# A change to a kernel

A Trainium2 kernel in Tile for eight cores. Each change is traced through the code before it is run; then its result is given, and at the end why.

## The inputs

From the reference program:

~~~python
D_MODEL = 1024
BATCH = 1
SEQ = 1024
DEPTH = 1
N_META = 16
ATTN_WIDTH = D_MODEL // 2
SSM_WIDTH = D_MODEL - ATTN_WIDTH
N_ATTN_HEADS = 4
QK_DIM = ATTN_WIDTH // N_ATTN_HEADS // 2
V_DIM = 2 * QK_DIM
ROT_DIM = QK_DIM // 4
ROPE_THETA = 500000.0
SSM_GROUP = 16
N_SSM_GROUPS = SSM_WIDTH // SSM_GROUP
SSM_STATE = 64
D_FF = -(-8 * D_MODEL // (3 * 256)) * 256
Q_BLOCK = 128
EPS = 1e-6
QK_COLS = N_ATTN_HEADS * QK_DIM
V_COLS = N_ATTN_HEADS * V_DIM
IN_COLS = 4 * QK_COLS + V_COLS + SSM_WIDTH
kernel_name = "hybrid_diffattn_s5_parallel_heads"
_first_inputs = setup_float32
_narrow_inputs = setup_float32
~~~

The reference program's inputs, by name, type and shape, before any split over the cores:

~~~text
x: bfloat16 [1, 1024, 1024]
meta: bfloat16 [16, 1024]
pre_mix_g: bfloat16 [1, 1024]
w_in: bfloat16 [1, 1024, 2048]
lambda_q1: bfloat16 [1, 64]
lambda_k1: bfloat16 [1, 64]
lambda_q2: bfloat16 [1, 64]
lambda_k2: bfloat16 [1, 64]
subln_g: bfloat16 [1, 128]
a_re: bfloat16 [1, 32, 64]
a_im: bfloat16 [1, 32, 64]
log_dt: bfloat16 [1, 32]
b_re: bfloat16 [1, 32, 64, 16]
b_im: bfloat16 [1, 32, 64, 16]
c_re: bfloat16 [1, 32, 16, 64]
c_im: bfloat16 [1, 32, 16, 64]
d_skip: bfloat16 [1, 512]
w_glu: bfloat16 [1, 512, 512]
b_glu: bfloat16 [1, 512]
ssm_out_g: bfloat16 [1, 512]
w_out: bfloat16 [1, 1024, 1024]
post_mix_g: bfloat16 [1, 1024]
pre_ffn_g: bfloat16 [1, 1024]
w_gate: bfloat16 [1, 1024, 2816]
w_up: bfloat16 [1, 1024, 2816]
w_down: bfloat16 [1, 2816, 1024]
post_ffn_g: bfloat16 [1, 1024]
~~~

## The kernel

This version passes the check below. Parts that the changes do not touch are left out, as marked.

~~~python
import math
import ml_dtypes
import numpy as np
import concourse.bass as bass
from concourse import mybir
from concourse.replica_groups import get_cc_xor_peer_info
BF = mybir.dt.bfloat16
F32 = mybir.dt.float32
ACT = mybir.ActivationFunctionType
ALU = mybir.AluOpType
AX = mybir.AxisListType
ALL8 = (("core_a", "core_b", "hbm"))
D = 1024
NM = 16
LP = 1040
EPS = 1e-6
DFF = 1408
NF = 11
NCH = 130
MAGIC = 12582912.0
NEG = -1.0e30
def input_shard_spec():
# ... lines 23 to 35 left out
def _const_a():
    c = np.zeros((128, 404), np.float32)
    c[:, 0:128] = np.eye(128)
    for n in range(64):
        c[64 + n, 128 + n] = 1.0
        c[n, 128 + 64 + n] = -1.0
    c[:, 256:385] = np.arange(1, 130)[None, :]
    c[:, 385:393] = np.arange(7, -1, -1)[None, :]
    c[:, 393:401] = np.arange(1, 9)[None, :]
    c[0:64, 401] = 1.0
    c[64:128, 401] = -1.0
    return c.astype(ml_dtypes.bfloat16)
def _const_b():
    c = np.zeros((128, 384), np.float32)
    q = np.arange(128)
    c[:, 0:128] = np.where(q[None, :] <= q[:, None], 0.0, NEG)
    c[:, 128:256] = np.where(q[:, None] <= q[None, :], 0.0, NEG)
    for i in range(8):
        for h in range(16):
            c[h, 256 + i * 16 + h] = 1.0
    return c.astype(ml_dtypes.bfloat16)
def _rope():
    pos = np.arange(LP, dtype=np.float32)
    inv = (500000.0 ** (-np.arange(0, 16, 2, dtype=np.float32) / 16)).astype(np.float32)
    ang = pos[None, :] * inv[:, None]
    cs = np.cos(ang)
    sn = np.sin(ang)
    both = np.stack([np.concatenate([cs, cs], 0), np.concatenate([-sn, sn], 0)], axis=1)
    return np.ascontiguousarray(both).astype(ml_dtypes.bfloat16)
def _selectors():
    c = np.zeros((128, 1376), np.float32)
    u = c[:, 0:480].reshape(128, 2, 240)
    y = c[:, 480:1376].reshape(128, 8, 112)
    for p in range(128):
        if p % 64 >= 32:
            u[p, (p // 16) % 2, 112 + p % 16] = 1.0
        y[p, p // 16, 48 + p % 16] = 1.0
    return c.astype(ml_dtypes.bfloat16)
def kernel(tc, ins, outs):
    nc = tc.nc
    out = outs[0]
    consts = [nc.inline_tensor(c, name=n) for n, c in (("ca_d", _const_a()), ("cb_d", _const_b()), ("rope_d", _rope()), ("sel_d", _selectors()))]
    with (
        tc.sbuf_pool(name="sb", bufs=1) as pool,
        tc.psum_pool(name="pp", bufs=1) as pp,
    ):
        _Kernel(nc, tc, ins, out, pool, pp, consts).run()
class _Kernel:
    def __init__(self, nc, tc, ins, out, pool, pp, consts):
        self.nc, self.tc, self.ins, self.out = nc, tc, ins, out
        self.pool, self.pp = pool, pp
        self.ca_d, self.cb_d, self.rope_d, self.sel_d = consts
        self.bulk = []
        self.gate = None
        self.qparts = {}
    def sb(self, shape, dt=BF, name=None, bufs=None, tag=None, keep=False):
        pool = self.pool if keep else self.cur
        kw = {}
        if bufs is not None:
            kw["bufs"] = bufs
        if tag is not None:
            kw["tag"] = tag
        return pool.tile(shape, dt, name=name, **kw)
    def bank(self):
        return self.pp.tile([128, 512], F32, name="mm", bufs=6)
    def warm(self, n, moving, bank=None):
        b = self.bank() if bank is None else bank
        for _ in range(n):
            self.nc.tensor.matmul(b[:], self.ident, moving, start=True, stop=True)
    def tbank(self):
        return self.pp.tile([128, 1024], BF, name="tp", bufs=2)
    def bulk_dma(self, out, in_):
        ins = self.nc.sync.dma_start(out=out, in_=in_)
        if self.gate is not None:
            self.tc.add_manual_dep(
                ins.ins, self.gate.ins.name,
                mybir.DependencyInfo(mybir.DependencyClass.Sync, mybir.DependencyReason.DATA),
                reason="after the attention exchange",
            )
            self.gate = None
        elif len(self.bulk) >= 2:
            self.tc.add_manual_dep(
                ins.ins, self.bulk[-2].ins.name,
                mybir.DependencyInfo(mybir.DependencyClass.Sync, mybir.DependencyReason.DATA),
                reason="few bulk loads in flight",
            )
        self.bulk.append(ins)
    def run(self):
        nc, tc, pool = self.nc, self.tc, self.pool
        sb = self.sb
        self.cur = pool
        self.ysend = sb([64, 8, 128], name="ysend")
        self.yrecv = sb([64, 8, 128], name="yrecv")
        self.osend = sb([128, 8, 128], name="osend")
        self.orecv = sb([128, 8, 128], name="orecv")
        self.h2 = sb([128, 2, 8, 128], name="h2")
        self.precv = sb([128, 1024], name="precv")
        self.fin = sb([128, 1024], name="fin")
        with tc.manual_schedule():
            group = [list(range(8))]
            with tc.sbuf_pool(name="early", bufs=1) as self.cur:
                with tc.collective(
                    replica_groups=group, shared_outs=[self.yrecv[:], self.orecv[:]], sems=2,
                ) as self.cc:
# ... lines 140 to 142 left out
                    self.glu()
            with tc.sbuf_pool(name="late", bufs=1, reuse_waits="tile") as self.cur:
                self.loads2()
                with tc.collective(
# ... lines 147 to 152 left out
    def loads(self):
        nc, ins, sb = self.nc, self.ins, self.sb
        V, P, A = nc.vector, nc.gpsimd, nc.scalar
        xs = [sb([128, 2, 1024], name="xi", bufs=4) for _ in range(4)]
        self.xs = xs
        wraw = sb([128, 8, 320], name="wraw")
# ... lines 159 to 166 left out
        A.dma_start(out=ca[:], in_=self.ca_d[:])
        self.ca = ca
        self.ident = ca[:, 0:128]
        self.swap = ca[:, 128:256]
        self.cidx = ca[:, 256:385]
# ... lines 172 to 180 left out
        A.dma_start(out=xm[:], in_=ins["meta"][:, :])
        gpre = sb([128, 8], name="gpre")
        A.dma_start(out=gpre[:], in_=ins["pre_mix_g"][0].rearrange("(k p) -> p k", p=128))
# ... lines 184 to 195 left out
        A.dma_start(out=b1[0:64], in_=ins["b_re"][0].rearrange("g p h -> p g h"))
        A.dma_start(out=b1[64:128], in_=ins["b_im"][0].rearrange("g p h -> p g h"))
# ... lines 198 to 288 left out
    def ssm_params_mm(self):
        nc, sb = self.nc, self.sb
        V = nc.vector
        dl = sb([4, 4], name="dl")
        V.tensor_scalar(dl[:], self.ident[0:4, 0:4], self.ldt[:], None, ALU.mult)
        ps = self.bank()
        id4 = self.ident[0:4, 0:4]
        for j in range(2):
            for d in range(2):
                nc.tensor.matmul(ps[d * 64:(d + 1) * 64, j * 4:j * 4 + 4], self.arow[:, j, :], id4, start=True, stop=True)
        nc.tensor.matmul(ps[:, 8:12], self.ones[0:4, :], dl[:], start=True, stop=True)
        self.pa_ps = ps
    def ssm_params_pa(self):
        sb = self.sb
        V = self.nc.vector
        pa = sb([128, 12], F32, name="pa")
        V.tensor_copy(pa[:], self.pa_ps[:, 0:12])
        self.pa = pa
        sgn = sb([128, 1], F32, name="sgn")
        V.tensor_copy(sgn[:], self.ca[:, 401:402])
        self.sgn = sgn
    def ssm_params_c_mm(self):
        nc, sb = self.nc, self.sb
        A = nc.scalar
        pb = self.bank()
        nc.tensor.matmul(pb[:, 0:64], self.swap, self.b1[:].rearrange("p a b -> p (a b)"), start=True, stop=True)
        cnr, cni = self.cn[:, 0], self.cn[:, 1]
        id64 = self.ident[0:64, 0:64]
        for o, (lo, hi) in ((64, (cnr, cnr)), (128, (cni, cni)), (192, (cnr, cni))):
            nc.tensor.matmul(pb[0:64, o:o + 64], lo, id64, start=True, stop=True)
            nc.tensor.matmul(pb[64:128, o:o + 64], hi, id64, start=True, stop=True)
        self.pb = pb
    def ssm_params_c_ev(self):
        sb = self.sb
        A = self.nc.scalar
# ... lines 324 to 334 left out
        self.cm, self.cc2, self.cs2 = cm, cc2, cs2
    def ssm_params_d(self):
        pd = self.bank()
        self.nc.tensor.matmul(pd[:, 0:4], self.rep16, self.dsk[:], start=True, stop=True)
        dcol = self.sb([128, 4], F32, name="dcol")
        self.nc.scalar.copy(dcol[:], pd[:, 0:4])
        self.dcol = dcol
    def ssm_params_a(self):
        nc, sb = self.nc, self.sb
        P = nc.gpsimd
        pa = self.pa
        are, aim = pa[:, 0:4], pa[:, 4:8]
# ... lines 347 to 358 left out
        kk = sb([128, 2, 4, 16], F32, name="kk")
        P.tensor_scalar(kk[:], turn[:], MAGIC, MAGIC, ALU.add, ALU.subtract)
        P.tensor_tensor(turn[:], turn[:], kk[:], ALU.subtract)
        den = sb([128, 4], F32, name="den")
        t4 = sb([128, 4], F32, name="t4")
# ... lines 364 to 367 left out
        self.marg, self.turn, self.are, self.aim = marg, turn, are, aim
    def ssm_params_dt(self):
        dt = self.sb([128, 4], F32, name="dt")
        self.nc.scalar.activation(dt[:], self.pa[:, 8:12], ACT.Exp)
        self.dt = dt
    def ssm_params_mag(self):
        nc, sb = self.nc, self.sb
        A = nc.scalar
        mag = sb([128, 4, 16], F32, name="mag")
        A.activation(mag[:], self.marg[:], ACT.Exp)
        self.mag = mag
    def ssm_params_act(self):
        nc, sb = self.nc, self.sb
        A = nc.scalar
        sc = sb([128, 2, 4, 16], F32, name="sc")
        A.activation(sc[:], self.turn[:], ACT.Sin, scale=6.2831845)
        self.sc = sc
    def ssm_params_a2(self):
        nc, sb = self.nc, self.sb
        P = nc.gpsimd
        V = nc.vector
        mag, turn, sc, are, aim = self.mag, self.turn, self.sc, self.are, self.aim
# ... lines 390 to 404 left out
        P.tensor_tensor(t6[:], nr[:], aim, ALU.mult)
        P.tensor_tensor(fi[:], fi[:], t6[:], ALU.subtract)
        self.fr, self.fi = fr, fi
        self.pre, self.pim = pre, pim
    def ssm_params_a2b(self, rden):
        P = self.nc.gpsimd
        P.tensor_tensor(self.fr[:], self.fr[:], rden[:], ALU.mult)
        P.tensor_tensor(self.fi[:], self.fi[:], rden[:], ALU.mult)
    def ssm_params_a3(self):
        sb = self.sb
        P = self.nc.gpsimd
# ... lines 416 to 420 left out
        bb2 = sb([128, 4, 16], F32, name="bb2")
        tb = sb([128, 4, 16], F32, name="tb")
        tb2 = sb([128, 4, 16], F32, name="tb2")
        P.tensor_tensor(bb[:], frb, b1[:], ALU.mult)
        P.tensor_tensor(tb[:], fib, b2[:], ALU.mult)
        P.tensor_tensor(bb[:], bb[:], tb[:], ALU.subtract)
        P.tensor_tensor(bb2[:], frb, b2[:], ALU.mult)
        P.tensor_tensor(tb2[:], fib, b1[:], ALU.mult)
        P.tensor_tensor(bb2[:], bb2[:], tb2[:], ALU.add)
        self.bbs = (bb, bb2)
    def ssm_params_z(self, gs):
        nc, sb = self.nc, self.sb
        P = nc.gpsimd
        mag, pre, pim = self.mag, self.pre, self.pim
        bb, bb2 = self.bbs
        Z = self.Z
        if 0 in gs:
            self.z1 = sb([128, 4, 8, 16], F32, name="z1", tag="s512", bufs=2)
            self.z2 = sb([128, 4, 8, 16], F32, name="z2", tag="s512", bufs=2)
        z1, z2 = self.z1, self.z2
        s3 = [128, 8, 16]
        for g in gs:
            P.tensor_tensor(z1[:, g], pre[:, g, 0:8].unsqueeze(2).broadcast_to(s3), bb[:, g].unsqueeze(1).broadcast_to(s3), ALU.mult)
            P.tensor_tensor(z2[:, g], pim[:, g, 0:8].unsqueeze(2).broadcast_to(s3), bb2[:, g].unsqueeze(1).broadcast_to(s3), ALU.mult)
    def ssm_params_z2a(self):
        self.nc.gpsimd.tensor_tensor(self.Z[:, :, 0:8, :], self.z1[:], self.z2[:], ALU.subtract)
    def ssm_params_z2(self):
        nc, sb = self.nc, self.sb
        P = nc.gpsimd
        mag, pre, pim = self.mag, self.pre, self.pim
        dg = sb([128, 4, 128], name="dg")
        P.tensor_tensor(
            dg[:], self.ident.unsqueeze(1).broadcast_to([128, 4, 128]),
            self.dcol[:].unsqueeze(2).broadcast_to([128, 4, 128]), ALU.mult,
        )
        self.dg = dg
        PA = sb([128, 4, 8], F32, name="PA")
        PB = sb([128, 4, 8], F32, name="PB")
        P.tensor_copy(PA[0:64], pre[0:64, :, 8:16])
        P.tensor_copy(PA[64:128], pim[64:128, :, 8:16])
        P.tensor_copy(PB[0:64], pim[0:64, :, 8:16])
        P.tensor_copy(PB[64:128], pre[64:128, :, 8:16])
        self.PA, self.PB = PA, PB
    def ssm_rot(self):
        nc, sb = self.nc, self.sb
        V, A = nc.vector, nc.scalar
        C2PI = 6.2831845
        rot = sb([128, 4, 129], F32, name="rot")
        kr = sb([128, 4, 129], F32, name="kr")
        cb = self.cidx.unsqueeze(1).broadcast_to([128, 4, 129])
        V.tensor_tensor(rot[:], self.turn[:, 0, :, 15:16].broadcast_to([128, 4, 129]), cb, ALU.mult)
        V.tensor_scalar(kr[:], rot[:], MAGIC, MAGIC, ALU.add, ALU.subtract)
        self.rot, self.kr = rot, kr
    def ssm_rot2(self):
        nc, sb = self.nc, self.sb
        V, A = nc.vector, nc.scalar
        C2PI = 6.2831845
        rot, kr = self.rot, self.kr
        V.tensor_tensor(rot[:], rot[:], kr[:], ALU.subtract)
        V.scalar_tensor_tensor(kr[:], rot[:], -1.0, rot[:], ALU.mult, ALU.max)
        rsin = sb([128, 4, 129], F32, name="rsin")
        rcos = sb([128, 4, 129], F32, name="rcos")
        A.activation(rsin[:], rot[:], ACT.Sin, scale=C2PI)
        A.activation(rcos[:], kr[:], ACT.Sin, scale=-C2PI, bias=self.halfpi[:])
        self.rsin, self.rcos = rsin, rcos
        A.copy(self.rho[:, :, 1:129], self.mag[:, :, 15:16].broadcast_to([128, 4, 128]))
    def ssm_params_e(self):
        nc, sb = self.nc, self.sb
        A = nc.scalar
        Zf = self.Z[:].rearrange("p g i h -> p g (i h)")
        E = sb([128, 4, 2, 128], name="E")
        for gp in range(2):
            pe = self.bank()
            for gg in range(2):
                g = gp * 2 + gg
                for s in range(2):
                    rhs = self.ident if s == 0 else self.swap
                    nc.tensor.matmul(pe[:, (gg * 2 + s) * 128:(gg * 2 + s + 1) * 128], Zf[:, g, 0:128], rhs, start=True, stop=True)
            A.copy(E[:, gp * 2:gp * 2 + 2].rearrange("p a b c -> p (a b c)"), pe[:])
        self.E = E
    def ssm_params_t(self):
        nc, sb = self.nc, self.sb
        A = nc.scalar
        Zf = self.Z[:].rearrange("p g i h -> p g (i h)")
        tp = self.bank()
        for g in range(4):
            nc.tensor.matmul(tp[:, g * 128:(g + 1) * 128], self.ident, self.dg[:, g], start=True, stop=False, skip_group_check=True)
            for j in range(8):
                nc.tensor.matmul(
                    tp[:, g * 128 + j * 16:g * 128 + j * 16 + 16],
                    Zf[:, g, (7 - j) * 16:(7 - j) * 16 + 128],
                    self.cm[:, g * 16:(g + 1) * 16], start=False, stop=True, skip_group_check=True,
                )
        T = sb([128, 4, 128], name="T")
        A.copy(T[:].rearrange("p a b -> p (a b)"), tp[:])
        self.T = T
    def ssm_params_c(self):
        nc, sb = self.nc, self.sb
        P = nc.gpsimd
        cim, cre, PA, PB = self.cc2, self.cs2, self.PA, self.PB
        s3 = [128, 8, 16]
        G = sb([128, 4, 8, 16], name="G")
        ga = sb([128, 4, 8, 16], F32, name="ga", tag="s512", bufs=2)
        gb = sb([128, 4, 8, 16], F32, name="gb", tag="s512", bufs=2)
        for g in range(4):
            gs = slice(g * 16, (g + 1) * 16)
            P.tensor_tensor(ga[:, g], PA[:, g].unsqueeze(2).broadcast_to(s3), cre[:, gs].unsqueeze(1).broadcast_to(s3), ALU.mult)
            P.tensor_tensor(gb[:, g], PB[:, g].unsqueeze(2).broadcast_to(s3), cim[:, gs].unsqueeze(1).broadcast_to(s3), ALU.mult)
        P.tensor_tensor(G[:], ga[:], gb[:], ALU.subtract)
        self.G = G
    def ssm_params_g2(self):
        nc, sb = self.nc, self.sb
        pg = self.bank()
        nc.tensor.matmul(pg[:], self.swap, self.G[:].rearrange("p g a b -> p (g a b)"), start=True, stop=True)
        G2 = sb([128, 4, 8, 16], name="G2")
        nc.scalar.copy(G2[:].rearrange("p g a b -> p (g a b)"), pg[:])
        self.G2 = G2
    def lam_a(self):
        nc, sb = self.nc, self.sb
        V = nc.vector
        lt = sb([1, 2, 64], F32, name="lt")
        lv = self.lam[:].rearrange("p (a b) c -> p a b c", b=2)
        nc.gpsimd.tensor_tensor(lt[:], lv[:, :, 0, :], lv[:, :, 1, :], ALU.mult)
        ls = sb([1, 2], F32, name="ls")
        lj = sb([1, 64], F32, name="lj")
        for j in range(2):
            nc.scalar.activation(lj[:], lt[:, j], ACT.Copy, accum_out=ls[:, j:j + 1])
        self.ls = ls
    def lam_b(self):
        nc, sb = self.nc, self.sb
        le = sb([1, 2], F32, name="le")
        nc.scalar.activation(le[:], self.ls[:], ACT.Exp)
        nl = sb([1, 1], F32, name="nl")
        nc.vector.scalar_tensor_tensor(nl[:], le[:, 1:2], -0.2, le[:, 0:1], ALU.add, ALU.subtract)
        self.nl = nl
    def lam_c(self):
        nc, sb = self.nc, self.sb
        pl = self.bank()
        nc.tensor.matmul(pl[:, 0:1], self.onesf[:], self.nl[:], start=True, stop=True)
        nlam = sb([128, 1], F32, name="nlam", keep=True)
        nc.vector.tensor_copy(nlam[:], pl[:, 0:1])
        self.nlam = nlam
    def early(self):
        nc, sb = self.nc, self.sb
        V, A, P = nc.vector, nc.scalar, nc.gpsimd
# ... lines 566 to 575 left out
        U = sb([128, 4, NCH], name="U")
        self.qT, self.kT, self.vt, self.U, self.ut = qT, kT, vt, U, ut
        junk = sb([128, 1024], name="junk", keep=True)
        self.junk = junk
        ssh = [sb([128, 5], F32, name="ssh", bufs=2) for _ in range(2)]
        V.memset(ssh[0][:, 4:5], 1.0)
        rh = [sb([128, 5], F32, name="rh", bufs=2) for _ in range(2)]
        rhl = [sb([128, 2, 5], name="rhl", bufs=2) for _ in range(2)]
        ssm_ = ssh[0][0:NM, 4:5]
        rm = rh[0][0:NM, 4:5]
        rml = rhl[0][0:NM, :, 4]
        Z = sb([128, 4, 15, 16], name="Z")
        V.memset(Z[:], 0.0)
        self.Z = Z
        rho = sb([128, 4, 129], F32, name="rho")
        V.memset(rho[:, :, 0:1], 0.0)
        self.rho = rho
        def xtile(i):
            return self.xs[i // 2][:, i % 2, :]
        def scaled(dst, src, n):
            V.tensor_tensor(wl[:, :, dst:dst + n], raw[:, :, src:src + n], gb.broadcast_to([128, 8, n]), ALU.mult)
        def square(i):
            A.activation(junk[:], xtile(i), ACT.Square, scale=1.0 / 32, accum_out=ssh[i // 4][:, i % 4:i % 4 + 1])
        def flip(xi, n, col, ev=True):
            tp = self.tbank()
            for k in range(8):
                nc.tensor.transpose(tp[:, k * 128:k * 128 + n], xi[:, k * 128:(k + 1) * 128], self.ident[0:n, 0:n])
            flips[col] = tp, n
            if ev:
                evac_col(col)
        flips = {}
        def evac_col(col):
            tp, n = flips[col]
            V.tensor_copy(xT[:, :, col:col + n], tp[:].rearrange("p (k c) -> p k c", c=128)[:, :, 0:n])
        def evac(i):
            evac_col(NM + i * 128)
        def flip_tile(i, ev=True):
            flip(xtile(i), 128, NM + i * 128, ev)
        def rstd_of(ss, r, w):
            P.tensor_scalar(r, ss, EPS, None, ALU.add)
            P.tensor_tensor(r, r, self.mhalf[0:r.shape[0], 0:w], ALU.pow)
        def rstd_x(h):
            n = 4 if h else 5
            rstd_of(ssh[h][:, 0:n], rh[h][:, 0:n], n)
        def split(h):
            n = 4 if h else 5
            V.tensor_copy(rhl[h][:, 0, 0:n], rh[h][:, 0:n])
            V.tensor_tensor(rhl[h][:, 1, 0:n], rh[h][:, 0:n], rhl[h][:, 0, 0:n], ALU.subtract)
        def proj_mm(ps, s, col, n):
            for k in range(8):
                nc.tensor.matmul(ps, wl[:, k, s:s + 128], xT[:, k, col:col + n], start=(k == 0), stop=(k == 7))
        def turned(p1, p2, col, n):
            t1 = sb([128, 512], name="t1", bufs=2)
            t2 = sb([128, 512], name="t2", bufs=2)
            V.tensor_tensor(t1[:, 0:n], p1, self.cos[:, col:col + n], ALU.mult)
            V.tensor_tensor(t2[:, 0:n], p2, self.sin[:, col:col + n], ALU.mult)
            V.tensor_tensor(t1[:, 0:n], t1[:, 0:n], t2[:, 0:n], ALU.add)
            return t1
        def rope(t, p2, R, col, n):
            rs = sb([128, 512], F32, name="rs", bufs=2)
            A.copy(rs[:, 0:n], R)
            V.tensor_tensor(ut[:, col:col + n], p2, rs[:, 0:n], ALU.mult)
            V.tensor_tensor(kT[0:64, col:col + n], t[64:128, 0:n], R[64:128, 0:n], ALU.mult)
            if col >= NM:
                V.tensor_tensor(qT[0:64, col - NM:col - NM + n], t[0:64, 0:n], R[0:64, 0:n], ALU.mult)
        def rows(ps, h, i, w):
            src = rhl[h][:, :, i] if w == 128 else rml
            for j in range(2):
                n = src.shape[0]
                nc.tensor.matmul(ps, src[:, j:j + 1].broadcast_to([n, 128]), self.ident[0:n, 0:n], start=(j == 0), stop=(j == 1))
        def proj_meta():
            b = self.bank()
            rows(b[:, 0:NM], None, None, NM)
            proj_mm(b[:, NM:2 * NM], 0, 0, NM)
            proj_mm(b[:, 2 * NM:3 * NM], 128, 0, NM)
            p2_ = b[:, 2 * NM:3 * NM]
            rope(turned(b[:, NM:2 * NM], p2_, 0, NM), p2_, b[:, 0:NM], 0, NM)
        def r_rows(h):
            R = self.bank()
            for i in range(4):
                rows(R[:, i * 128:(i + 1) * 128], h, i, 128)
            return R
        def p_half(h, s, warm=0):
            p = self.bank()
            self.warm(warm, self.xs[0][:, 0, 0:512], p)
            proj_mm(p[:], s, NM + h * 512, 512)
            return p
        def vproj_mm(h):
            ps = self.bank()
            self.vps = ps
            for a in range(4):
                for k in range(8):
                    c = NM + h * 512 + a * 128
                    nc.tensor.matmul(ps[:, a * 128:(a + 1) * 128], xT[:, k, c:c + 128], wl[:, k, 256:384], start=(k == 0), stop=(k == 7))
        def vproj_ev(h):
            ps = self.vps
            for a in range(4):
                A.activation(vt[:, 1 + h * 4 + a, 0:128], ps[:, a * 128:(a + 1) * 128], ACT.Copy, scale=rh[h][:, a:a + 1])
        def vproj_meta():
            ps = self.bank()
            for k in range(8):
                nc.tensor.matmul(ps[0:NM, 0:128], xT[:, k, 0:NM], wl[:, k, 256:384], start=(k == 0), stop=(k == 7))
            A.activation(vt[0:NM, 0, 0:128], ps[0:NM, 0:128], ACT.Copy, scale=rm)
        def chunked():
            uv = ut[:].rearrange("p (c j) -> p j c", j=8)
            for gp in range(2):
                pu = self.bank()
                b = 64 * gp
                for gg in range(2):
                    for j in range(8):
                        nc.tensor.matmul(
                            pu[:, gg * NCH:(gg + 1) * NCH], self.selu[b:b + 64, gg, (7 - j) * 16:(7 - j) * 16 + 128],
                            uv[b:b + 64, j, :], start=(j == 0), stop=(j == 7),
                        )
                A.copy(U[:, gp * 2:gp * 2 + 2, :], pu[:, 0:2 * NCH].rearrange("p (g c) -> p g c", c=NCH))
        flip_tile(0, ev=False)
        self.ssm_params_mm()
        self.ssm_params_pa()
        square(0)
        A.activation(junk[0:NM, :], self.xm[:], ACT.Square, scale=1.0 / 32, accum_out=ssm_)
        self.ssm_params_dt()
        evac(0)
        flip_tile(1)
        flip(self.xm[:], NM, 0)
        square(1)
        scaled(128, 8, 8)
        scaled(136, 0, 8)
        scaled(192, 72, 8)
        scaled(200, 64, 8)
        scaled(0, 0, 128)
        self.ssm_params_a()
        self.ssm_params_mag()
        square(2)
        square(3)
        self.ssm_params_act()
        rstd_x(0)
        self.ssm_params_a2()
        flip_tile(2)
        flip_tile(3)
        rden = sb([128, 4], F32, name="rden")
        V.reciprocal(rden[:], self.den[:])
        self.ssm_params_a2b(rden)
        self.ssm_params_c_mm()
        self.ssm_params_c_ev()
        self.ssm_params_a3()
        square(4)
        flip_tile(4)
        flip_tile(5)
        p1a = p_half(0, 0)
        square(5)
        square(6)
        square(7)
        self.ssm_params_z((0, 1))
        rstd_x(1)
        self.ssm_params_z((2, 3))
        self.ssm_params_z2a()
        split(0)
        scaled(160, 128, 32)
        scaled(224, 160, 32)
        self.ssm_rot()
        flip_tile(6)
        flip_tile(7)
        p2a = p_half(0, 128)
        R0 = r_rows(0)
        ta = turned(p1a[:], p2a[:], NM, 512)
        p1b = p_half(1, 0)
        rope(ta, p2a[:], R0[:], NM, 512)
        split(1)
        p2b = p_half(1, 128)
        R1 = r_rows(1)
        tb = turned(p1b[:], p2b[:], NM + 512, 512)
        proj_meta()
        rope(tb, p2b[:], R1[:], NM + 512, 512)
        scaled(256, 192, 128)
        self.ssm_params_d()
        self.ssm_params_z2()
        self.qmax_tile(0, defer=True)
        self.qmax_tile(1, defer=True)
        chunked()
        self.ssm_params_e()
        vproj_meta()
        vproj_mm(0)
        self.qmax_reduce(0)
        self.qmax_reduce(1)
        self.ssm_rot2()
        self.ssm_params_c()
        self.qmax_tile(2)
        self.qmax_tile(3)
        self.ssm_states()
        vproj_ev(0)
        self.qmax_rows(0)
        self.ssm_params_t()
        self.ssm_params_g2()
        self.ssm_scan()
        self.probs(0)
        self.probs(1)
        self.qmax_tile(4)
        self.qmax_tile(5, defer=True)
        vproj_mm(1)
        vproj_ev(1)
        self.ssm_out()
        self.qmax_reduce(5)
        self.qmax_tile(6)
        self.ssm_gelu_half(0)
        self.qmax_tile(7)
        self.ssm_gelu_half(1)
        self.ssm_send()
        self.qmax_rows(1)
        self.attend_pair(0)
        self.lam_a()
        self.lam_b()
        self.attend_pair(1)
        self.probs(2)
        self.lam_c()
        self.probs(3, {2: 4, 4: 5})
        self.attend(3)
        cc = self.cc
        inc = cc.remote_dma_broadcast_einops(self.orecv[:], self.osend[:], remote_sem=cc.sems[1], rearrange="R p S f -> S p R f")
        cc.wait_inc(cc.sems[1], inc, acquire=[self.orecv[:]])
        self.glu_z()
    def ssm_states(self):
        nc, sb = self.nc, self.sb
        V = nc.vector
        U, E = self.U, self.E
        vr = sb([128, 4, 129], F32, name="vr")
        vr2 = sb([128, 4, 129], F32, name="vr2")
        for gp in range(2):
            for s, tab, dst in ((0, self.rcos, vr), (1, self.rsin, vr2)):
                ps = self.bank()
                for gg in range(2):
                    g = gp * 2 + gg
                    nc.tensor.matmul(ps[:, gg * 129:(gg + 1) * 129], E[:, g, s, :], U[:, g, 0:129], start=True, stop=True)
                V.tensor_tensor(dst[:, gp * 2:gp * 2 + 2, :], ps[:, 0:258].rearrange("p (a b) -> p a b", b=129), tab[:, gp * 2:gp * 2 + 2, :], ALU.mult)
        self.vr, self.vr2 = vr, vr2
    def ssm_scan(self):
        nc, sb = self.nc, self.sb
        V = nc.vector
        vr, vr2 = self.vr, self.vr2
        V.tensor_tensor(vr[:], vr[:], vr2[:], ALU.add)
        w = sb([128, 4, 129], F32, name="w")
        V.tensor_tensor_scan(
            w[:].rearrange("p a b -> p (a b)"), self.rho[:].rearrange("p a b -> p (a b)"),
            vr[:].rearrange("p a b -> p (a b)"), 0.0, ALU.mult, ALU.add,
        )
        XA = sb([128, 4, 128], name="XA")
        XB = sb([128, 4, 128], name="XB")
        nc.gpsimd.tensor_tensor(XA[:], w[:, :, 1:129], self.rcos[:, :, 1:129], ALU.mult)
        V.tensor_tensor(XB[:], w[:, :, 1:129], self.rsin[:, :, 1:129], ALU.mult)
        self.XA, self.XB = XA, XB
    def ssm_out(self):
        nc, sb = self.nc, self.sb
        V, A = nc.vector, nc.scalar
        U, XA, XB = self.U, self.XA, self.XB
        yp = self.bank()
        for g in range(4):
            o = yp[:, g * 128:(g + 1) * 128]
            nc.tensor.matmul(o, self.T[:, g, :], U[:, g, 2:130], start=True, stop=False)
            nc.tensor.matmul(o, self.G[:, g].rearrange("p a b -> p (a b)"), XA[:, g, :], start=False, stop=False)
            nc.tensor.matmul(o, self.G2[:, g].rearrange("p a b -> p (a b)"), XB[:, g, :], start=False, stop=True)
        ys = sb([128, 4, 128], name="ys")
        A.copy(ys[:].rearrange("p a b -> p (a b)"), yp[:])
        self.ys = ys
    def ssm_gelu_half(self, hf):
        nc = self.nc
        ys = self.ys
        yo = self.bank()
        for j in range(8):
            ov = yo[0:64, :].rearrange("p (c j) -> p j c", j=8)[:, j, :]
            for g in range(4):
                nc.tensor.matmul(
                    ov, self.sely[:, j, (3 - g) * 16:(3 - g) * 16 + 64], ys[:, g, hf * 64:(hf + 1) * 64],
                    start=(g == 0), stop=(g == 3),
                )
        nc.scalar.activation(self.ysend[:, hf * 4:hf * 4 + 4, :].rearrange("p a b -> p (a b)"), yo[0:64, :], ACT.Gelu)
    def ssm_send(self):
        cc = self.cc
        inc = cc.remote_dma_broadcast_einops(self.yrecv[:], self.ysend[:], remote_sem=cc.sems[0], rearrange="R p S f -> S p R f")
        cc.wait_inc(cc.sems[0], inc, acquire=[self.yrecv[:]])
    def qmax_tile(self, i, defer=False):
        nc = self.nc
        qT, kT = self.qT, self.kT
        K = NM + 128 * (i + 1)
        parts = []
        for lo in range(0, K, 512):
            hi = min(K, lo + 512)
            ps = self.bank()
            dlo = max(lo, K - 128)
            diag = dlo < hi
            if diag:
                nc.tensor.matmul(
                    ps[:, dlo - lo:hi - lo], self.ident, self.mq[:, dlo - (K - 128):hi - (K - 128)],
                    start=True, stop=False, skip_group_check=True,
                )
            nc.tensor.matmul(
                ps[:, 0:hi - lo], qT[:, i * 128:(i + 1) * 128], kT[:, lo:hi],
                start=not diag, stop=True, skip_group_check=diag,
            )
            parts.append(ps[:, 0:hi - lo])
        self.qparts[i] = parts
        if not defer:
            self.qmax_reduce(i)
    def qmax_reduce(self, i):
        V = self.nc.vector
        if i % 4 == 0:
            self.negm = self.sb([128, 4], name="negm", bufs=2)
        parts = self.qparts[i]
        col = self.negm[:, i % 4:i % 4 + 1]
        if len(parts) == 1:
            V.tensor_reduce(col, parts[0], AX.X, ALU.max, negate=True)
            return
        mx = self.sb([128, 4], F32, name="mx", bufs=4)
        for c, p in enumerate(parts):
            V.tensor_reduce(mx[:, c:c + 1], p, AX.X, ALU.max)
        V.tensor_reduce(col, mx[:, 0:len(parts)], AX.X, ALU.max, negate=True)
    def qmax_rows(self, half, warm=0):
        nc = self.nc
        pm = self.bank()
        self.warm(warm, self.xs[0][:, 0, 0:512], pm)
        for t in range(4):
            nc.tensor.matmul(pm[0:1, t * 128:(t + 1) * 128], self.negm[:, t:t + 1], self.ident, start=True, stop=True)
        dst = self.qT[64:65, half * 512:(half + 1) * 512]
        if half:
            nc.vector.tensor_copy(dst, pm[0:1, :])
        else:
            nc.scalar.copy(dst, pm[0:1, :])
    def probs(self, grp, between={}):
        nc, sb = self.nc, self.sb
        A = nc.scalar
        qT, kT = self.qT, self.kT
        a, b = grp * 2, grp * 2 + 1
        q0 = grp * 256
        pt = sb([128, 8, 256], name="pt", bufs=2)
        ptm = sb([NM, 256], name="ptm", bufs=2)
        pmeta = self.bank()
        nc.tensor.matmul(pmeta[0:NM, 0:256], kT[:, 0:NM], qT[:, q0:q0 + 256], start=True, stop=True)
        A.activation(ptm[:], pmeta[0:NM, 0:256], ACT.Exp, scale=0.125)
        for j0 in range(0, b + 1, 2):
            ps = self.bank()
            for jj in range(2):
                j = j0 + jj
                kk = kT[:, NM + j * 128:NM + (j + 1) * 128]
                o = jj * 256
                if j >= a:
                    nc.tensor.matmul(ps[:, o:o + 128], self.ident, self.mk, start=True, stop=False, skip_group_check=True)
                if j < b:
                    nc.tensor.matmul(ps[:, o:o + 256], kk, qT[:, q0:q0 + 256], start=j < a, stop=True, skip_group_check=j >= a)
                else:
                    nc.tensor.matmul(ps[:, o:o + 128], kk, qT[:, q0 + 128:q0 + 256], start=False, stop=True, skip_group_check=True)
            n = 512 if j0 + 1 < b else 384
            A.activation(
                pt[:, j0:j0 + 2, :].rearrange("p a b -> p (a b)")[:, 0:n], ps[:, 0:n], ACT.Exp, scale=0.125,
            )
            if j0 in between:
                self.attend_tile(between[j0])
        if not hasattr(self, "pts"):
            self.pts = {}
        self.pts[grp] = (pt, ptm)
    def attend(self, grp):
        self.attend_tile(grp * 2)
        self.attend_tile(grp * 2 + 1)
    def attend_pair(self, grp):
        nc, sb = self.nc, self.sb
        V = nc.vector
        vt = self.vt
        pt, ptm = self.pts[grp]
        b = grp * 2 + 1
        po = self.bank()
        for t in range(2):
            i = grp * 2 + t
            o_ = po[:, t * 129:t * 129 + 129]
            nc.tensor.matmul(o_, ptm[:, t * 128:(t + 1) * 128], vt[0:NM, 0, :], start=True, stop=False)
            for j in range(i + 1):
                o = 0 if j == b else t * 128
                nc.tensor.matmul(o_, pt[:, j, o:o + 128], vt[:, 1 + j, :], start=False, stop=(j == i))
        rl = sb([128, 2], F32, name="rl2", bufs=2)
        pv = po[:, 0:258].rearrange("p (t c) -> p t c", c=129)
        V.reciprocal(rl[:], pv[:, :, 128])
        V.tensor_tensor(
            self.osend[:, grp * 2:grp * 2 + 2, :], pv[:, :, 0:128],
            rl[:].unsqueeze(2).broadcast_to([128, 2, 128]), ALU.mult,
        )
    def attend_tile(self, i, X=None):
        nc, sb = self.nc, self.sb
        V = nc.vector
# ... lines 960 to 963 left out
        po = self.bank()
        nc.tensor.matmul(po[:, 0:129], ptm[:, t * 128:(t + 1) * 128], vt[0:NM, 0, :], start=True, stop=False)
        for j in range(i + 1):
            o = 0 if j == b else t * 128
            nc.tensor.matmul(po[:, 0:129], pt[:, j, o:o + 128], vt[:, 1 + j, :], start=False, stop=(j == i))
        rl = sb([128, 1], F32, name="rl", bufs=4)
        V.reciprocal(rl[:], po[:, 128:129])
        if X is None:
            self.last_o = V.tensor_scalar(self.osend[:, i, :], po[:, 0:128], rl[:], None, ALU.mult)
        else:
            X.activation(self.osend[:, i, :], po[:, 0:128], ACT.Copy, scale=rl[:])
    def glu_z(self):
        nc, sb = self.nc, self.sb
        V, A, P = nc.vector, nc.scalar, nc.gpsimd
        yt = self.tbank()
        for s in range(8):
            nc.tensor.transpose(yt[:, s * 64:(s + 1) * 64], self.yrecv[:, s, :], self.ident[0:64, 0:64])
        zp = self.bank()
        nc.tensor.matmul(zp[:], self.ones[0:1, :], self.bg[:], start=True, stop=False)
        for s in range(8):
            nc.tensor.matmul(zp[:], self.yrecv[:, s, :], self.wglu[:, s, :], start=False, stop=(s == 7))
        th = sb([128, 512], F32, name="th")
        A.activation(th[:], zp[:], ACT.Tanh, scale=0.5)
# ... lines 987 to 995 left out
    def glu(self):
        nc, sb = self.nc, self.sb
        V, A, P = nc.vector, nc.scalar, nc.gpsimd
# ... lines 999 to 1004 left out
        for k in range(4):
            nc.tensor.transpose(tp[:, k * 128:(k + 1) * 128], yn[:, k * 128:(k + 1) * 128], self.ident)
        self.warm(4, self.wo[:, 0, 0:512])
        ynT = sb([128, 4, 128], name="ynT", keep=True)
# ... lines 1009 to 1013 left out
    def heads(self):
        sb = self.sb
        V, A = self.nc.vector, self.nc.scalar
        ov = self.orecv[:].rearrange("p (h b) v -> p h b v", b=2)
        od = sb([128, 4, 128], F32, name="od", keep=True)
        so = sb([128, 4], F32, name="so", keep=True)
        for j in range(2):
            c = slice(j * 2, j * 2 + 2)
            V.scalar_tensor_tensor(od[:, c], ov[:, c, 1, :], self.nlam[:], ov[:, c, 0, :], ALU.mult, ALU.add)
            for k in range(j * 2, j * 2 + 2):
                A.activation(self.junk[:, k * 128:(k + 1) * 128], od[:, k], ACT.Square, scale=128 ** -0.5, accum_out=so[:, k:k + 1])
        self.od, self.so = od, so
    def mix(self):
        nc, sb = self.nc, self.sb
        V, A, P = nc.vector, nc.scalar, nc.gpsimd
# ... lines 1029 to 1031 left out
        def from_y(ks):
            for k in ks:
                for hf in range(2):
                    nc.tensor.matmul(ms[hf][:], self.ynT[:, k - 4, :], self.wo[:, k, hf * 512:(hf + 1) * 512], start=(k == 4), stop=False)
        from_y((4, 5))
        wb = self.bank()
        od, so = self.od, self.so
        on = sb([128, 4, 128], name="on")
# ... lines 1040 to 1043 left out
        for j in range(2):
# ... lines 1045 to 1047 left out
            for k in range(j * 2, j * 2 + 2):
                nc.tensor.transpose(tp[:, k * 128:(k + 1) * 128], on[:, k, :], self.ident)
            o_, i_ = onT[:, c].rearrange("p a b -> p (a b)"), tp[:, j * 256:j * 256 + 256]
            if j:
# ... lines 1052 to 1055 left out
        for hf, ks in ((0, (0, 1)), (1, (0, 1)), (0, (2, 3)), (1, (2, 3))):
            for k in ks:
                nc.tensor.matmul(ms[hf][:], onT[:, k, :], self.wo[:, k, hf * 512:(hf + 1) * 512], start=False, stop=(k == 3))
        self.warm(6, self.wo[:, 0, 0:512], wb)
        hres = sb([128, 1024], F32, name="hres")
# ... lines 1061 to 1072 left out
        for hf in range(2):
            for k in range(hf * 4, hf * 4 + 4):
                nc.tensor.transpose(tp[:, k * 128:(k + 1) * 128], hn[:, k * 128:(k + 1) * 128], self.ident)
            V.tensor_tensor(
                self.h2[:, 0, hf * 4:hf * 4 + 4], tp[:, hf * 512:hf * 512 + 512].rearrange("p (k c) -> p k c", c=128),
# ... lines 1078 to 1081 left out
    def rstd2(self, s, name):
        r = self.sb([128, 1], F32, name="r2" + name)
        self.nc.scalar.activation(r[:], s[:, 1:2], ACT.Sqrt, bias=s[:, 2:3])
        self.nc.vector.reciprocal(r[:], r[:])
        return r
    def sq_half(self, src, s, hf):
        A = self.nc.scalar
        A.activation(self.junk[:, hf * 512:hf * 512 + 512], src, ACT.Square, scale=1.0 / 32, accum_out=s[:, hf:hf + 1])
        if hf == 0:
            A.activation(s[:, 2:3], s[:, 0:1], ACT.Identity, bias=self.epsc[:])
    def residual(self, banks, gain, base, out, mg, name):
        nc = self.nc
        V, A = nc.vector, nc.scalar
        s = self.sb([128, 3], F32, name="s2" + name)
        for hf in range(2):
            c = slice(hf * 512, hf * 512 + 512)
            self.sq_half(banks[hf][:], s, hf)
            V.tensor_tensor(mg[:, c], banks[hf][:], gain[:, c], ALU.mult)
        r = self.rstd2(s, name)
        for hf in range(2):
            c = slice(hf * 512, hf * 512 + 512)
            V.scalar_tensor_tensor(out[:, c], mg[:, c], r[:], base[:, c], ALU.mult, ALU.add)
    def pair_send(self, dst, src, sem):
        tc, cc = self.tc, self.cc
        for arm in tc.SwitchCoreId([mybir.EngineType.Pool], n=256):
            peer = get_cc_xor_peer_info(arm.logical % 128, 1, node_id_4=arm.node_id_4)
            cc.remote_dma(
                dst, src, remote_sem=sem, pid=peer.peer_pid,
                routing_id=peer.peer_routing_id, dma_engine_mask=peer.peer_dma_mask,
            )
            cc.wait_inc(sem, bin(peer.peer_dma_mask).count("1"), acquire=[dst])
    def ffn(self):
        nc, sb = self.nc, self.sb
        V, A, P = nc.vector, nc.scalar, nc.gpsimd
        f = sb([128, NF, 2, 128], name="f")
        h2 = self.h2
        NOWN = 6
        banks = {}
        def gate_up(t, s):
            if t not in banks:
                banks[t] = self.bank()
            bv = banks[t][:].rearrange("p (w s c) -> p w s c", w=2, s=2)
            for j, w in enumerate((self.wg, self.wu)):
                for k in range(8):
                    o = bv[:, j] if s is None else bv[:, j, s]
                    mv = h2[:, :, k, :] if s is None else h2[:, s, k, :]
                    nc.tensor.matmul(o, w[:, k, t * 128:(t + 1) * 128], mv, start=(k == 0), stop=(k == 7))
        def act(t):
            b = banks[t]
            g = sb([128, 256], name="g", bufs=3)
            A.activation(g[:], b[:, 0:256], ACT.Silu)
            V.tensor_tensor(f[:, t].rearrange("p a b -> p (a b)"), b[:, 256:512], g[:], ALU.mult)
# ... lines 1134 to 1143 left out
        for hf in range(2):
# ... lines 1145 to 1148 left out
            self.pair_send(self.precv[:, c], self.psend[:, c], self.cc.sems[(1, 6)[hf]])
        pm = [self.bank(), self.bank()]
        for hf in range(2):
            for t in range(NF):
                nc.tensor.matmul(pm[hf][:], f[:, t, 0, :], self.wd[:, t, hf * 512:(hf + 1) * 512], start=(t == 0), stop=False)
            nc.tensor.matmul(pm[hf][:], self.ident, self.precv[:, hf * 512:(hf + 1) * 512], start=False, stop=True)
        ft = sb([128, 1024], F32, name="ft")
        self.residual(pm, self.p2g, self.hres, self.fin, ft, "f")
    def finish(self):
        nc, tc, cc = self.nc, self.tc, self.cc
        gath = self.gath
        NP = 4
        W = 1024 // NP
# ... lines 1162 to 1186 left out
~~~

## The check

Each version is built for the chip and then run in the instruction-level simulator with its race detector on. The run must end, and the outputs must be finite and agree with the reference within bounds. A version can fail by a data race, a semaphore race, a deadlock, NaN or inf, wrong values, a read of memory that it has not written, or a refusal by the build. The simulator fills memory that was never written with NaN and refuses most reads of bytes that still belong to an earlier tile. Tile gives a tile its slot at its first write; tiles of one tag take their slots in the order in which the code first writes them, while other ready work may be reordered; a deadlock over slots is found when the kernel is built.

## Change 1, to the kernel above

~~~diff
--- before.py
+++ after.py
@@ -88,6 +88,7 @@
         self.bulk = []
         self.gate = None
         self.qparts = {}
+        self.negms = {}
     def sb(self, shape, dt=BF, name=None, bufs=None, tag=None, keep=False):
         pool = self.pool if keep else self.cur
         kw = {}
@@ -473,11 +474,11 @@
         self.rot, self.kr = rot, kr
     def ssm_rot2(self):
         nc, sb = self.nc, self.sb
-        V, A = nc.vector, nc.scalar
+        A = nc.scalar
         C2PI = 6.2831845
         rot, kr = self.rot, self.kr
-        V.tensor_tensor(rot[:], rot[:], kr[:], ALU.subtract)
-        V.scalar_tensor_tensor(kr[:], rot[:], -1.0, rot[:], ALU.mult, ALU.max)
+        nc.gpsimd.tensor_tensor(rot[:], rot[:], kr[:], ALU.subtract)
+        A.activation(kr[:], rot[:], ACT.Abs)
         rsin = sb([128, 4, 129], F32, name="rsin")
         rcos = sb([128, 4, 129], F32, name="rcos")
         A.activation(rsin[:], rot[:], ACT.Sin, scale=C2PI)
@@ -624,10 +625,12 @@
         def proj_mm(ps, s, col, n):
             for k in range(8):
                 nc.tensor.matmul(ps, wl[:, k, s:s + 128], xT[:, k, col:col + n], start=(k == 0), stop=(k == 7))
-        def turned(p1, p2, col, n):
+        def turned(p1, p2, col, n, mid=None):
             t1 = sb([128, 512], name="t1", bufs=2)
             t2 = sb([128, 512], name="t2", bufs=2)
             V.tensor_tensor(t1[:, 0:n], p1, self.cos[:, col:col + n], ALU.mult)
+            if mid is not None:
+                mid()
             V.tensor_tensor(t2[:, 0:n], p2, self.sin[:, col:col + n], ALU.mult)
             V.tensor_tensor(t1[:, 0:n], t1[:, 0:n], t2[:, 0:n], ALU.add)
             return t1
@@ -688,14 +691,14 @@
                             uv[b:b + 64, j, :], start=(j == 0), stop=(j == 7),
                         )
                 A.copy(U[:, gp * 2:gp * 2 + 2, :], pu[:, 0:2 * NCH].rearrange("p (g c) -> p g c", c=NCH))
-        flip_tile(0, ev=False)
+        flip_tile(0)
+        flip_tile(1, ev=False)
         self.ssm_params_mm()
         self.ssm_params_pa()
         square(0)
         A.activation(junk[0:NM, :], self.xm[:], ACT.Square, scale=1.0 / 32, accum_out=ssm_)
         self.ssm_params_dt()
-        evac(0)
-        flip_tile(1)
+        evac(1)
         flip(self.xm[:], NM, 0)
         square(1)
         scaled(128, 8, 8)
@@ -727,8 +730,6 @@
         square(7)
         self.ssm_params_z((0, 1))
         rstd_x(1)
-        self.ssm_params_z((2, 3))
-        self.ssm_params_z2a()
         split(0)
         scaled(160, 128, 32)
         scaled(224, 160, 32)
@@ -740,52 +741,52 @@
         ta = turned(p1a[:], p2a[:], NM, 512)
         p1b = p_half(1, 0)
         rope(ta, p2a[:], R0[:], NM, 512)
+        self.ssm_rot2()
+        self.ssm_params_z((2, 3))
+        self.ssm_params_z2a()
         split(1)
+        self.ssm_params_d()
         p2b = p_half(1, 128)
         R1 = r_rows(1)
-        tb = turned(p1b[:], p2b[:], NM + 512, 512)
+        tb = turned(p1b[:], p2b[:], NM + 512, 512, mid=lambda: scaled(256, 192, 128))
         proj_meta()
+        self.ssm_params_z2()
+        vproj_mm(0)
         rope(tb, p2b[:], R1[:], NM + 512, 512)
-        scaled(256, 192, 128)
-        self.ssm_params_d()
-        self.ssm_params_z2()
-        self.qmax_tile(0, defer=True)
-        self.qmax_tile(1, defer=True)
+        vproj_ev(0)
+        self.qmax_tile(0)
+        self.qmax_tile(1)
+        self.ssm_params_e()
         chunked()
-        self.ssm_params_e()
+        self.qmax_tile(2)
+        self.ssm_params_c()
+        self.ssm_states()
+        self.qmax_tile(3, defer=True)
         vproj_meta()
-        vproj_mm(0)
-        self.qmax_reduce(0)
-        self.qmax_reduce(1)
-        self.ssm_rot2()
-        self.ssm_params_c()
-        self.qmax_tile(2)
-        self.qmax_tile(3)
-        self.ssm_states()
-        vproj_ev(0)
+        self.ssm_params_t()
+        self.qmax_tile(4, defer=True)
+        self.ssm_scan()
+        self.lam_a()
+        self.qmax_reduce(3)
+        self.qmax_reduce(4)
+        self.ssm_params_g2()
         self.qmax_rows(0)
-        self.ssm_params_t()
-        self.ssm_params_g2()
-        self.ssm_scan()
+        self.ssm_out()
+        vproj_mm(1)
+        self.ssm_gelu_half(0)
+        self.qmax_tile(5)
+        self.ssm_gelu_half(1)
+        self.ssm_send()
+        vproj_ev(1)
+        self.qmax_tile(6)
+        self.qmax_tile(7)
         self.probs(0)
         self.probs(1)
-        self.qmax_tile(4)
-        self.qmax_tile(5, defer=True)
-        vproj_mm(1)
-        vproj_ev(1)
-        self.ssm_out()
-        self.qmax_reduce(5)
-        self.qmax_tile(6)
-        self.ssm_gelu_half(0)
-        self.qmax_tile(7)
-        self.ssm_gelu_half(1)
-        self.ssm_send()
+        self.lam_b()
         self.qmax_rows(1)
         self.attend_pair(0)
-        self.lam_a()
-        self.lam_b()
+        self.probs(2)
         self.attend_pair(1)
-        self.probs(2)
         self.lam_c()
         self.probs(3, {2: 4, 4: 5})
         self.attend(3)
@@ -877,9 +878,9 @@
     def qmax_reduce(self, i):
         V = self.nc.vector
         if i % 4 == 0:
-            self.negm = self.sb([128, 4], name="negm", bufs=2)
+            self.negms[i // 4] = self.sb([128, 4], name="negm", bufs=2)
         parts = self.qparts[i]
-        col = self.negm[:, i % 4:i % 4 + 1]
+        col = self.negms[i // 4][:, i % 4:i % 4 + 1]
         if len(parts) == 1:
             V.tensor_reduce(col, parts[0], AX.X, ALU.max, negate=True)
             return
@@ -892,7 +893,7 @@
         pm = self.bank()
         self.warm(warm, self.xs[0][:, 0, 0:512], pm)
         for t in range(4):
-            nc.tensor.matmul(pm[0:1, t * 128:(t + 1) * 128], self.negm[:, t:t + 1], self.ident, start=True, stop=True)
+            nc.tensor.matmul(pm[0:1, t * 128:(t + 1) * 128], self.negms[half][:, t:t + 1], self.ident, start=True, stop=True)
         dst = self.qT[64:65, half * 512:(half + 1) * 512]
         if half:
             nc.vector.tensor_copy(dst, pm[0:1, :])
~~~

### Trace

1. Hunks in diff order:
 - `__init__`: adds dict `self.negms`.
 - `ssm_rot2`: the subtract on `rot` moves to `nc.gpsimd`; `kr` is written by `A.activation(kr[:], rot[:], ACT.Abs)`. Tiles `rot`, `kr`, [128,4,129] F32.
 - `turned`: optional `mid()` between the `t1` and `t2` multiplies.
 - Head of `early`: `flip_tile(0)` evacuates at once, `flip_tile(1, ev=False)` with a later `evac(1)`; tag `tp`, 2 slots.
 - Middle and tail of `early`: `ssm_params_z((2, 3))`, `ssm_params_z2a`, `ssm_rot2`, `ssm_params_d`, `vproj`, `qmax`, `probs`, `lam` and `ssm` calls are reordered; tag `mm` (6 banks), `pt`/`ptm`/`negm` (2 slots), `s512` (2).
 - `qmax_reduce`, `qmax_rows`: `negm` is looked up by half.

2. `tp` slots. flip 0 takes slot 0 and is evacuated inside `flip` (`if ev: evac_col(col)`). flip 1 takes slot 1. `evac(1)` looks up column 16+128=144, which `flip_tile(1)` stored by `flips[col] = tp, n`. It precedes `flip(self.xm[:], NM, 0)`, the third tile, which reuses flip 0's slot, already read. At most two are live.

3. `ssm_rot2`: are the operands legal and written? `rot` and `kr` are SBUF F32, so GpSimd may read them, since neither lies in PSUM. `ssm_rot` writes both, after `ssm_params_a` set `turn`; it is called before `p2a`, and `ssm_rot2` comes after `rope(ta...)`. Abs on ScalarE gives max(-x, x) exactly; the Trainium skill lists abs among the cheap functions in every table set. `kr` is read by the subtract, then overwritten by Abs, which also reads the new `rot`; Tile tracks that dependency. `mag` exists (`ssm_params_mag`), and `rho` had its column 0 memset. No name `V` remains in the body. GpSimd neighbours: `rstd_x(1)` before, z work on groups 2 and 3 after; each core stays on its own partitions for all of these.

4. z work. `z1`, `z2` are created under `if 0 in gs` in the `(0, 1)` call; `(2, 3)` fills the rest, and `ssm_params_z2a` then reads all four groups. First reader of `Z` rows 0..7 is `ssm_params_e`, later. `ga`, `gb` share `s512` with `z1`, `z2`: their last read is in `z2a`, before `ssm_params_c`. `ssm_params_d` now precedes `ssm_params_z2`, which needs `dcol`; `PA`, `PB` precede `ssm_params_c`. Closed in both directions.

5. `mid`. The lambda writes `wl[:, :, 256:384]` on VectorE between `t1` and `t2` of `tb`. Could VectorE wait on something the tensor queue issues after it? The `t1` multiply needs p1b, `t2` needs p2b; both matmul groups read `wl` columns 0..255 and are written before `turned` in the code. `vproj_mm(0)`, the first reader of 256..383, is written after. No cycle. The `t1`/`t2` order remains ta, tb, meta; the meta tile takes ta's slot after `rope(ta...)`.

6. `mm` banks, numbered in printed call order from `ssm_params_mm` (1). Banks allocated in omitted lines cannot be counted.
 - 1 pa_ps, read at once; 2 pb (its evacuation is partly left out).
 - 3 p1a, 4 p2a, 5 R0. `turned` ends 3. 6 p1b. `rope` ends 4 and 5.
 - 7 pd, copied at once. 8 p2b, 9 R1; live 6, 8, 9. `turned` ends 6. 10 meta; 11 `vps`; live 8, 9, 11. `rope(tb)` ends 8 and 9; `vproj_ev(0)` ends 11.
 - 12 and 13 qmax 0, 1 (K=144, 272, one bank each), reduced at once. 14, 15 E. 16, 17 chunked. 18 qmax 2 (K=400). 19 to 22 states, each read by a VectorE multiply before the next.
 - 23, 24 qmax 3 deferred (K=528: 512+16). 25 vproj_meta, 26 T. 27, 28 qmax 4 deferred (K=656). Live: 23, 24, 27, 28, four of six.

7. Can the deferral wedge the slots? Even with strict rotation, 27 follows 21 and 28 follows 22, both read in `ssm_states`. 29 (`ssm_params_g2`) follows 23; `qmax_reduce(3)` reads 23 and 24 before it in the code, and `qmax_reduce(4)` reads 27, 28. 30 is the rows bank. 31 yp, 32 `vps` for half 1, 33 gelu, 34 and 35 qmax 5, 36 gelu. 37 and 38 are qmax 6, with 38 following 32, which `vproj_ev(1)` has read just before. 39 to 41 are qmax 7 (K=1040, three parts; `mx` has four columns). Beyond that each probs bank is read by its own Exp. Live never exceeds six under either rotation or a free pool.

8. Engine crossings around the scan. GpSimd order: `ssm_params_c`, XA, then the lam_a multiply; ScalarE's lam_a copies wait for GpSimd, which waits for VectorE's scan, which waits for states. VectorE reaches the scan before the two reductions, and PE's qmax 4 does not need lam_a. The chain only points backwards in the code.

9. `negm`. Tile 4's reduction now runs before `qmax_rows(0)`; would half 0 read the wrong tile? `negms[0]` was filled by i=0,1,2,3 and `negms[1]` is created at i=4, in the second of two slots. `qmax_rows(0)` uses `self.negms[half]`, so index 0. Tiles 4,5,6,7 of half 1 are all reduced before `qmax_rows(1)`. The old single `self.negm` would have been wrong here; the dict closes it.

10. Row 64 of `qT`. qmax must read columns before that row changes: tiles 0..3 (columns 0..511) all issue before `qmax_rows(0)`, tiles 4..7 (512..1023) before `qmax_rows(1)`. `probs(0)`, `probs(1)` follow rows 0; `probs(2)`, `probs(3)` follow rows 1. The initial value of row 64 lies in omitted lines, untouched.

11. Probs slots. `probs(2)` takes pt(0)'s slot, released by `attend_pair(0)` just before; `probs(3)` takes pt(1)'s, released by `attend_pair(1)`. Whether `probs(2)` ahead of `attend_pair(0)` would wedge is not traced here; it does not stand ahead of it. `vt` rows 1..4 and the meta row come from `vproj_ev(0)` and `vproj_meta`; rows 5..8 from `vproj_ev(1)`, which precedes every attend call.

12. Remaining producers: `U` (`chunked`) and `E` precede `ssm_states`; `ut` has all three ropes before `chunked`; `T`, `G`, `G2`, XA, XB precede `ssm_out`. `lam_a`, `lam_b`, `lam_c` keep their order. `ssm_send` still follows both gelu halves, with the same `cc.sems[0]` and buffers, identically on every core. `self.vps` is consumed before it is rebound: ev(0) before mm(1). No tile is added, so space is unchanged.

13. Weighing: no unordered access, early read or slot cycle turns up in the printed lines. The riskiest new access is the half-0 read of `negm` after half 1's tile exists, closed by `self.negms[half][:, t:t + 1]`; next is the four-bank hold by qmax 3 and 4, closed by `self.qmax_reduce(3)` ahead of `self.ssm_params_g2()`. The forecast is a pass, with residual doubt for omitted lines.

Verdict before the run: it passes the check (chance of passing: 88 in 100).

### Result

The version passed the check.

## Why change 1 passed

A near version read memory that it had not written, or went out of bounds:

~~~text
concourse.bass_interp.WorkerFailure: Worker process crashed during simulation: 1 (exit code 1), 2 (exit code 1), 3 (exit code 1), 4 (exit code 1), 5 (exit code 1), 6 (exit code 1), 7 (exit code 1), 8 (exit code 1)
Worker 1 raised RuntimeError: Attempt to read data for sbuf tensor negm_766 (id: 125) accessed memory that's uninitialized
(The other workers' errors are in this exception's `raised`, and on stderr.)
~~~

From that version to this one:

~~~diff
--- before.py
+++ after.py
@@ -89,4 +89,5 @@
         self.gate = None
         self.qparts = {}
+        self.negms = {}
     def sb(self, shape, dt=BF, name=None, bufs=None, tag=None, keep=False):
         pool = self.pool if keep else self.cur
@@ -878,7 +879,7 @@
         V = self.nc.vector
         if i % 4 == 0:
-            self.negm = self.sb([128, 4], name="negm", bufs=2)
+            self.negms[i // 4] = self.sb([128, 4], name="negm", bufs=2)
         parts = self.qparts[i]
-        col = self.negm[:, i % 4:i % 4 + 1]
+        col = self.negms[i // 4][:, i % 4:i % 4 + 1]
         if len(parts) == 1:
             V.tensor_reduce(col, parts[0], AX.X, ALU.max, negate=True)
@@ -893,5 +894,5 @@
         self.warm(warm, self.xs[0][:, 0, 0:512], pm)
         for t in range(4):
-            nc.tensor.matmul(pm[0:1, t * 128:(t + 1) * 128], self.negm[:, t:t + 1], self.ident, start=True, stop=True)
+            nc.tensor.matmul(pm[0:1, t * 128:(t + 1) * 128], self.negms[half][:, t:t + 1], self.ident, start=True, stop=True)
         dst = self.qT[64:65, half * 512:(half + 1) * 512]
         if half:
~~~

The change issues `self.qmax_tile(4, defer=True)` and then `self.qmax_reduce(4)` before `self.qmax_rows(0)`. At i=4 the test `i % 4 == 0` makes a second `negm` tile while half 0's four maxima are still to be read, and this is the place where the reordering could most easily break.

In the near version `self.negm` is one name. Reduction 4 rebinds it and fills only column 0, because 4 % 4 = 0. `qmax_rows(0)` then reads columns 0 to 3 of that tile, and columns 1 to 3 have no writer yet. The message names uninitialized memory in `negm_766`. It names no instruction, so the matmuls of `qmax_rows(0)` are the likely readers.

In this version `self.negms[i // 4]` keeps the halves apart, and `self.negms[half][:, t:t + 1]` reads the tile filled by reductions 0 to 3. `bufs=2` lets both tiles live together. The deciding rule comes from the code: a Python name means the tile last bound to it. In the kernel before the change, `self.qmax_rows(0)` stood before `self.qmax_tile(4)`, and that order protected the single name.

On a chip. No chip run of this version is shown, and a pass in the simulator leaves that open.

The trace in hindsight. The forecast was right. Step 9 decided it: "The old single `self.negm` would have been wrong here; the dict closes it", which the near version's run bears out. The recount agrees: K is 528, 656 and 1040 for tiles 3, 4 and 7, giving 2, 2 and 3 banks; bank 29 follows 23 and bank 38 follows 32.

Step 11's question whether `probs(2)` before `attend_pair(0)` "would wedge" is not run and stays open. Steps 6 and 10 touch left-out lines, for the evacuation of `pb` and the first value of row 64. The pass settles, for the build and simulator, the doubts over the slots of `mm`, `tp` and `pt`.

To carry over. When calls that rebind an attribute on `self` are reordered, check at each reader which call bound the name last and which columns of that tile are written by then.
